# A change to a kernel

A Trainium2 kernel in raw Bass. Each change is traced through the code before it is run; then its result is given, and at the end why.

## The inputs

From the reference program:

~~~python
D_MODEL = 1024
BATCH = 1
SEQ = 1024
DEPTH = 1
DEC_BATCH = 8
DEC_SEQ = 1
PAST_LEN = 4096
PAGE_SIZE = 128
MLA_HEADS = 8
MLA_NOPE = 64
MLA_ROPE = 32
MLA_VDIM = 64
MLA_Q_RANK = 256
MLA_KV_RANK = 128
MLA_SCALE = (MLA_NOPE + MLA_ROPE) ** -0.5
ROPE_THETA = 10000.0
Q_BLOCK = 128
GLA_HEADS = 4
GLA_DK = 64
GLA_DV = 128
GLA_GATE_RANK = 16
GLA_TAU = 16.0
GLA_CHUNK = 64
MLA_WIDTH = MLA_HEADS * MLA_VDIM
GLA_WIDTH = GLA_HEADS * GLA_DV
MIX_WIDTH = MLA_WIDTH + GLA_WIDTH
IN_SPLITS = (MLA_Q_RANK, MLA_KV_RANK, MLA_ROPE, MLA_WIDTH, GLA_HEADS * GLA_DK, GLA_HEADS * GLA_DK, GLA_WIDTH, GLA_GATE_RANK, GLA_WIDTH)
IN_WIDTH = MLA_Q_RANK + MLA_KV_RANK + MLA_ROPE + MLA_WIDTH + 2 * GLA_HEADS * GLA_DK + GLA_WIDTH + GLA_GATE_RANK + GLA_WIDTH
DEEPNORM_ALPHA = (2 * DEPTH) ** 0.25
DEEPNORM_BETA = (8 * DEPTH) ** -0.25
NORM_EPS = 1e-6
kernel_name = "hybrid_mla_gla_deepnorm_adaln_step"
F32 = jnp.float32
~~~

The reference program's inputs, by name, type and shape:

~~~text
x_prompt: float32 [1, 1024, 1024]
x_sample: float32 [8, 1, 1024]
cache_kv_latent: float32 [1, 320, 128, 128]
cache_k_rope: float32 [1, 320, 128, 32]
state_gla: float32 [1, 8, 4, 64, 128]
page_table: int32 [8, 32]
c_prompt: float32 [1, 1024]
c_sample: float32 [8, 1024]
w_ada: float32 [1, 1024, 3072]
b_ada: float32 [1, 3072]
w_in: float32 [1, 1024, 2480]
q_norm_g: float32 [1, 256]
w_uq: float32 [1, 256, 768]
kv_norm_g: float32 [1, 128]
w_uk: float32 [1, 128, 8, 64]
w_uv: float32 [1, 128, 8, 64]
w_gate_up: float32 [1, 16, 256]
b_gate: float32 [1, 256]
gla_norm_g: float32 [1, 4, 128]
w_out: float32 [1, 1024, 1024]
ln_g: float32 [1, 1024]
ln_b: float32 [1, 1024]
~~~

## The kernel

This version passes the check below. Parts that the changes do not touch are left out, as marked.

~~~python
from contextlib import ExitStack
import numpy as np
import concourse.bass as bass
from concourse import mybir
F32 = mybir.dt.float32
F32R = mybir.dt.float32r
I32 = mybir.dt.int32
U8 = mybir.dt.uint8
ALU = mybir.AluOpType
ACT = mybir.ActivationFunctionType
AX_X = mybir.AxisListType.X
P = 128
D = 1024
SEQ = 1024
NB = 8
PAST, PAGE = 4096, 128
H, NOPE, ROPE, VD = 8, 64, 32, 64
QK = NOPE + ROPE
QR, KVR = 256, 128
GH, DK, DV, GR = 4, 64, 128, 16
W_CQ, W_CKV, W_KR, W_GM, W_GQ, W_GK, W_GV, W_GL, W_GG, W_END = (
# ... lines 22 to 24 left out
MLA_SCALE = float(QK) ** -0.5
GLA_SCALE = float(DK) ** -0.5
# ... lines 27 to 34 stand in the diff
SUBS = PAGE // ROWS
PAGES = P // SUBS
# ... lines 37 to 40 left out
CN = 8432
NEG = -1.0e30
LN_EXP_SET = 6
def shape_constants():
# ... lines 45 to 50 left out
    sums = np.zeros((P, LEVELS + 1, P), np.float32)
# ... lines 52 to 60 left out
    low = np.stack([m[32 * g:32 * g + 32, WIDE:, 32 * g:32 * g + 32] for g in range(4)]).reshape(P, -1)
# ... lines 62 to 68 left out
    c["rope"] = np.ascontiguousarray(
        t.reshape(T + 1, P, 2, ROPE).transpose(1, 0, 2, 3)).astype(np.float32)
    fold = np.zeros((P, 32), np.float32)
    for g in range(4):
        for b in range(NB):
# ... lines 74 to 84 stand in the diff
    c["own"] = own
    own8 = np.zeros((NB, NB), np.float32)
    own8[np.arange(NB), np.arange(NB)] = 1
# ... lines 88 to 90 left out
def hybrid_step(nc, a, o):
    with ExitStack() as ctx:
        def sb(name, shape, dt=F32):
            return ctx.enter_context(nc.sbuf_tensor("s_" + name, shape, dt))
        def sem(name):
            return ctx.enter_context(nc.semaphore(name))
        def in_turn(*uses):
            views = []
            for name, shape, dt in uses[:-1]:
# ... lines 100 to 109 stand in the diff
        KTh = kt_buf[0:QK, :].rearrange("p (h s) -> p h s", h=H)
        w_out = kt_buf[:].rearrange("p (k n) -> p k n", k=KT)
        mixT = act_buf
        ident = sb("ident", [P, P])
        after = sb("after", [P, P])
        future = sb("future", [P, P])
        N_PAIRS = (LEVELS - WIDE) * 32
# ... lines 117 to 119 left out
        rope = sb("rope", [P, T + 1, 2, ROPE])
        fold = sb("fold", [P, 32])
        own = sb("own", [P, NB, NB])
# ... lines 123 to 129 stand in the diff
        g_q = sb("g_q", [P, QR])
        g_kv = sb("g_kv", [P, KVR])
# ... lines 132 to 138 stand in the diff
        banks = ctx.enter_context(nc.psum_tensor("banks", [P, 8, 512], F32))
        taken = [0]
        def carve(n, *dims, rows=P, at=None, region=None):
            region = C if region is None else region
            start = taken[0] if at is None else at
            taken[0] = start + n
            v = region[0:rows, start:start + n]
            if len(dims) > 1:
                names = "abcd"[:len(dims)]
                v = v.rearrange(f"p ({' '.join(names)}) -> p {' '.join(names)}",
# ... lines 149 to 177 stand in the diff
        lnss = carve(2)
        rstd = carve(2)
# ... lines 180 to 201 left out
        taken[0] = 0
        sums = carve((LEVELS + 1) * P, region=act_flat)
# ... lines 204 to 206 left out
        taken[0] = 0
# ... lines 208 to 217 left out
        taken[0] = 0
# ... lines 219 to 239 left out
        taken[0] = LAST * LAT
# ... lines 241 to 244 left out
        taken[0] = 0
# ... lines 246 to 256 left out
        idx = ctx.enter_context(nc.sbuf_tensor("s_idx", [P, NSTEPS], I32))
        taken[0] = 0
        state = carve(NB * 2 * DV, NB, 2, DV, region=kt_buf)
        s_kz = carve(NB * 256, NB, 256, rows=NB, region=kt_buf)
        taken[0] = 0
        latT = [carve(4 * 512, 4, 512) for _ in range(2)]
        kroT = [carve(4 * P, 4, P) for _ in range(2)]
# ... lines 264 to 270 stand in the diff
        s_la = carve(256, rows=NB)
# ... lines 272 to 277 left out
        taken[0] = 0
        w_out_hi = carve(KT * D, KT, D, region=z_parts)
        m_hi, m_lo = ([carve(KT * P, KT, P, region=z_parts) for _ in range(2)] for _ in range(2))
        taken[0] = 0
# ... lines 282 to 292 left out
        assert taken[0] <= CN, taken[0]
# ... lines 294 to 301 stand in the diff
        chain_a = sem("chain_a")
        x_transposed = sem("x_transposed")
        x_copied = sem("x_copied")
        c_transposed = sem("c_transposed")
        ada_used = sem("ada_used")
        sproj_part = sem("sproj_part")
# ... lines 308 to 315 stand in the diff
        w_ready = sem("w_ready")
        proj_done = sem("proj_done")
        proj_copied = sem("proj_copied")
        sproj_done = sem("sproj_done")
        sproj_copied = sem("sproj_copied")
        silu_done = sem("silu_done")
# ... lines 322 to 355 left out
        sums_in = sem("sums_in")
# ... lines 357 to 441 left out
        def V(j, h):
            return z[:, j, W_GQ + VD * h:W_GQ + VD * h + VD]
        def gT(i):
# ... lines 445 to 450 stand in the diff
        def hold(eng):
            eng.sem_inc(held, 1)
        CONSTS = [
            (ident[:], a["c_ident"]), (after[:], a["c_after"]),
            (future[:], a["c_future"]), (pairs_f, a["c_pairs"]), (rope[:], a["c_rope"]),
# ... lines 456 to 462 stand in the diff
            (gain[:], a["gla_norm_g"].rearrange("h v -> v h")),
            (g_q[:], a["q_norm_g"].to_broadcast([P, QR])),
            (g_kv[:], a["kv_norm_g"].to_broadcast([P, KVR])),
# ... lines 466 to 511 stand in the diff
                sp.dma_start(o["kr_prompt"][0, 0, P * t:P * t + P, :], kr96[t % 2][:, NOPE:QK]).then_inc(kv_out[t % 2], 16)
                sp.wait_ge(a_copied, 3 * t + 3)
                sp.dma_start(KTh[NOPE:QK, 1:H, P * t:P * t + P],
                             KTh[NOPE:QK, 0:1, P * t:P * t + P].to_broadcast([ROPE, H - 1, P])).then_inc(kr_in, 16)
            sp.wait_ge(S_ready, 2 * T)
            st_p = o["st_prompt"][0, 0].rearrange("(hp par) d e -> par d hp e", par=2)
            for par in range(2):
                sp.dma_start(st_p[par], S[64 * par:64 * par + 64, :, :]).then_inc(S_out, 16)
# ... lines 520 to 547 left out
            with sp.Fori(0, T - 1, 1) as t:
# ... lines 549 to 551 left out
                sp.dma_start(o["y_prompt"][0, bass.ds(t * P, P), :], y_t).then_inc(y_out, 16)
# ... lines 553 to 557 left out
            for s_ in kv_out:
                sp.wait_ge(s_, 16 * T)
        @block.gpsimd
        def _(pool):
# ... lines 562 to 574 stand in the diff
                nc.gpsimd.memset(v, 0.0).then_inc(padded, 1)
            nc.gpsimd.memset(glT, 1.0).then_inc(padded, 1)
            nc.gpsimd.memset(S, 0.0).then_inc(padded, 1)
            nc.gpsimd.memset(attm, 0.0).then_inc(padded, 1)
# ... lines 579 to 595 left out
            def gather(n):
                at = bass.IndirectOffsetOnAxis(ap=idx[:, n:n + 1], axis=0)
# ... lines 598 to 614 left out
            def low_mixed(t, u):
                pool.wait_ge(h_hi_ready, t + (2 * KT + 1))
                hold(pool)
                nc.gpsimd.tensor_tensor(m_lo[u], mixT[:, :, bass.ds(t * P, P)], m_hi[u], ALU.subtract).then_inc(m_staged, 1)
            for t in range(2):
                low_mixed(t, t)
            with pool.Fori(1, T // 2, 1) as j:
                for u in range(2):
# ... lines 623 to 672 stand in the diff
            n_a = 0
            def rms(t):
                n0 = n_a
                nc.scalar.activation(junk[:, 0:QR], z[:, t, W_CQ:W_CKV], ACT.Square, accum_out=ss[:, 0:1]).then_inc(chain_a, 1)
                nc.scalar.activation(junk[:, QR:QR + KVR], z[:, t, W_CKV:W_KR], ACT.Square, accum_out=ss[:, 1:2]).then_inc(chain_a, 1)
                act.wait_ge(chain_a, n0 + 2)
                nc.scalar.activation(lnss[:, 0:1], ss[:, 0:1], ACT.Ln, bias=eps_t[:], scale=1.0 / QR).then_inc(chain_a, 1)
                nc.scalar.activation(lnss[:, 1:2], ss[:, 1:2], ACT.Ln, bias=eps_t[:], scale=1.0 / KVR).then_inc(chain_a, 1)
                act.wait_ge(chain_a, n0 + 4)
# ... lines 682 to 708 left out
            def soft(t):
                n0 = n_a
# ... lines 711 to 715 left out
            def decay(t, c):
                hp, half = c % 2, c // 2
# ... lines 718 to 739 left out
            def o_stats(t):
                n0 = n_a
# ... lines 742 to 797 left out
            for s in range(len(STEPS) + LAG):
                if s < len(STEPS):
# ... lines 800 to 807 left out
                    nc.scalar.activation(Pm[s % 3][:, 0:w], score_bank(s)[:, 0:w], ACT.Exp, bias=nmx[:, s % 4:s % 4 + 1],
                                         scale=MLA_SCALE, accum_out=rsum[:, s % 4:s % 4 + 1]).then_inc(p_ready, 1)
# ... lines 810 to 893 left out
            def deviation(t, rows):
                act.wait_ge(y_var, t + 1)
                nc.scalar.activation(lr[0:rows, 0:1], bag[0:rows, 1:2], ACT.Ln, bias=eps_t[0:rows], scale=1.0).then_inc(chain_a, 1)
                act.wait_ge(chain_a, t + (n_a + 11))
                nc.scalar.activation(lr[0:rows, 1:2], lr[0:rows, 0:1], ACT.Exp, scale=-0.5).then_inc(y_rstd, 1)
            deviation(0, NB)
            deviation(1, P)
            with act.Fori(0, T // 2 - 1, 1) as j:
                for u in range(2):
                    act.wait_ge(y_proj, j * 2 + (u + 3))
                    hold(act)
                    high_mixed(j * 2 + (u + 2), u)
                    deviation(j * 2 + (u + 2), P)
# ... lines 907 to 964 stand in the diff
            dve.wait_ge(padded, 8)
            dve.wait_ge(masks_ready, 1)
            def norm_rows(t):
                n0 = n_d
# ... lines 969 to 1053 left out
            for k in range(-2, T + 1):
# ... lines 1055 to 1058 left out
                if k + 2 < T:
                    n_d = gate_parts(k + 2)
                    n_d = norm_rows(k + 2)
# ... lines 1062 to 1223 left out
            nc.vector.tensor_tensor(selw, wt.unsqueeze(3).to_broadcast([P, NB, SPLITS, 32]),
                                    sel[:].unsqueeze(1).unsqueeze(1).to_broadcast([P, NB, SPLITS, 32]), ALU.mult).then_inc(f_dm, 1)
# ... lines 1226 to 1229 left out
            dve.wait_ge(chain_d, n_d)
# ... lines 1231 to 1233 left out
            nc.vector.tensor_copy(oT_lat, banks[:, 4, 0:256].rearrange("p (f x) -> p f x", f=2)).then_inc(f_dm, 1)
            dve.wait_ge(p_pe, PREP["v"])
# ... lines 1236 to 1242 stand in the diff
            def norm_out(t, rows, gate, bk):
                v = slice(0, rows)
                at = lambda c: t * 5 + (n_d + c)
# ... lines 1246 to 1249 left out
                nc.vector.scalar_tensor_tensor(out=r_t[v], in0=x_t[v], scalar=ALPHA, in1=r_t[v], op0=ALU.mult, op1=ALU.add).then_inc(chain_d, 1)
                dve.wait_ge(chain_d, at(1))
# ... lines 1252 to 1258 left out
                nc.vector.tensor_scalar(y_t[v], r_t[v], bag[v, 0:1], lr[v, 1:2], ALU.subtract, ALU.mult).then_inc(chain_d, 1)
                dve.wait_ge(chain_d, at(4))
                nc.vector.tensor_tensor(y_t[v], y_t[v], g_ln[v], ALU.mult).then_inc(chain_d, 1)
                dve.wait_ge(chain_d, at(5))
                nc.vector.tensor_tensor(y_t[v], y_t[v], b_ln[v], ALU.add).then_inc(y_ready, 1)
            norm_out(0, NB, gateS, 4)
            with dve.Fori(0, T // 2, 1) as j:
                for u in range(2):
                    norm_out(j * 2 + (u + 1), P, gateP, 2 * u)
# ... lines 1268 to 1348 stand in the diff
            pe.wait_ge(padded, 8)
            def latent_rows(t):
# ... lines 1351 to 1355 left out
                nc.tensor.transpose(banks[0:QK, 6, 384:512], kr96[t % 2], ident[:]).then_inc(a_transposed, 1)
# ... lines 1357 to 1380 left out
            def decays(t, c):
                hp, half = c % 2, c // 2
# ... lines 1383 to 1416 left out
            def far_products(t):
# ... lines 1418 to 1424 left out
                for hp in range(2):
                    for blk in range(2):
                        for par in range(2):
                            rows, c0, at = slice(64 * par, 64 * par + 64), P * hp + 64 * blk, 96 - 32 * blk
# ... lines 1429 to 1473 left out
            for k in range(-2, T + 1):
# ... lines 1475 to 1501 left out
                    gated_columns(k - 1)
# ... lines 1503 to 1508 stand in the diff
                hp = p % 4
# ... lines 1510 to 1721 left out
            last.then_inc(sproj_done, 1)
# ... lines 1723 to 1727 left out
            def project_out(t, u, first):
                pe.wait_ge(m_staged, t + 1)
                if not first:
# ... lines 1731 to 1737 stand in the diff
                        for n, (m_, w_) in enumerate(((m_hi, w_out_hi), (m_hi, w_out_lo), (m_lo, w_out_hi))):
                            last = nc.tensor.matmul(banks[:, 2 * u + q, :], m_[u][:, k, :], w_[:, k, 512 * q:512 * q + 512],
# ... lines 1740 to 1778 left out
~~~

## The check

Each version is built for the chip and then run in the instruction-level simulator with its race detector on. The run must end, and the outputs must be finite and agree with the reference within bounds. A version can fail by a data race, a semaphore race, a deadlock, NaN or inf, wrong values, a read of memory that it has not written, or a refusal by the build. The simulator fills memory that was never written with NaN and refuses most reads of bytes that still belong to an earlier tile.

## Change 1, to the kernel above

~~~diff
--- before.py
+++ after.py
@@ -27,8 +27,9 @@
 TAU = 16.0
 T = SEQ // P
 KT = D // P
-CH = 248
-NCH = W_END // CH
+EDGES = (0, 448, 956, 1462, W_GG, W_GG + 256, W_END)
+NCH = len(EDGES) - 1
+HALF = SEQ // 2
 LEVELS = 7
 WIDE = 2
 ROWS = 16
@@ -74,11 +75,12 @@
             fold[32 * g + b, b] = 1
     c["fold"] = fold
     c["sel"] = (r[:, None] % H == np.arange(32)[None, :] % H).astype(np.float32)
-    g1 = np.zeros((64, 2, P + 32), np.float32)
+    g1 = np.zeros((P, 2, P + 32), np.float32)
     for ch in range(2):
-        g1[32 * ch + NB, ch, :P] = 1
-        for b in range(NB):
-            g1[32 * ch + b, ch, P + b] = 1
+        for part in (0, 64):
+            g1[part + 32 * ch + NB, ch, :P] = 1
+            for b in range(NB):
+                g1[part + 32 * ch + b, ch, P + b] = 1
     c["pick"] = g1
     own = np.zeros((P, NB, NB), np.float32)
     own[:, np.arange(NB), np.arange(NB)] = 1
@@ -100,10 +102,13 @@
                 with nc.sbuf_tensor("s_" + name, shape, dt) as v:
                     views.append(v)
             return views + [sb(*uses[-1])]
-        z_parts, z = in_turn(("out_parts", [P, KT * D + 4 * KT * P], F32R), ("z", [P, T, W_END], F32))
-        x_buf, h_hi, w_out_lo, kt_buf = in_turn(("x", [P, KT * SEQ], F32), ("h_hi", [P, KT, SEQ], F32R),
-                                                ("w_out_lo", [P, KT, D], F32R), ("kt", [P, H * SEQ], F32))
-        hT, h_lo, act_buf = in_turn(("hT", [P, KT, SEQ], F32), ("h_lo", [P, KT, SEQ], F32R), ("mixT", [P, KT, SEQ], F32))
+        z_parts, z_r, z = in_turn(("out_parts", [P, KT * D + 4 * KT * P], F32R), ("z_r", [P, T, W_END], F32R),
+                                  ("z", [P, T, W_END], F32))
+        x_buf, h_b, w_out_lo, kt_buf = in_turn(("x", [P, KT * SEQ], F32), ("h_b", [P, 2, KT, HALF], F32R),
+                                               ("w_out_lo", [P, KT, D], F32R), ("kt", [P, H * SEQ], F32))
+        h_a, act_buf = in_turn(("h_a", [P, 2, KT, HALF], F32R), ("mixT", [P, KT, SEQ], F32))
+        h_hi = [h_a[:, 0], h_b[:, 0]]
+        h_lo = [h_a[:, 1], h_b[:, 1]]
         C_parts, C = in_turn(("w_parts", [P, CN], F32R), ("temps", [P, CN], F32))
         zs = sb("zs", [NB, W_END])
         x_all = x_buf[:].rearrange("p (t d) -> p t d", t=T)
@@ -123,7 +128,7 @@
         own8 = sb("own8", [NB, NB])
         sub = sb("sub", [P, 1])
         sel = sb("sel", [P, 32])
-        w_uq = sb("w_uq", [P, 2, H * QK])
+        F, w_uq = in_turn(("front", [P, 2 * H * QK], F32), ("w_uq", [P, 2, H * QK], F32))
         w_uk = sb("w_uk", [P, H * NOPE])
         w_uv = sb("w_uv", [P, H * VD])
         w_gu = sb("w_gu", [GR + 1, GH * DK])
@@ -132,7 +137,7 @@
         b_gt = sb("b_gt", [P, GH * DK])
         g_gla = sb("g_gla", [P, GH * DV])
         gain = sb("gain", [P, GH])
-        modB = sb("modB", [64, 512])
+        modB = sb("modB", [P, 512])
         hsT = sb("hsT", [P, KT, 32])
         eps_t = sb("eps_t", [P, 1])
         mixTs = hsT
@@ -149,29 +154,36 @@
                                 **{k: d for k, d in zip(names, dims)})
             return v
         z_flat = z[:].rearrange("p t n -> p (t n)")
-        NADA = 6
-        ada_ring = [z_flat[:, i * 3 * D:(i + 1) * 3 * D] for i in range(NADA)]
+        ada_ring = [z_flat[:, 2 * D * k:2 * D * k + 2 * D] for k in range(KT)]
+        ada_gate = z[:, :, W_END - D:W_END]
+        H0, L0 = EDGES[1], EDGES[1] + HALF
+        taken[0] = KT * 2 * D
+        c_in = carve(D, rows=9, region=z_flat)
+        modA = carve(512, region=z_flat)
         taken[0] = 0
-        c_in = carve(D, rows=9)
-        c_act = carve(D, rows=9)
-        cT = carve(KT * 32, KT, 32)
-        x_s = carve(D, rows=NB)
-        xsT = carve(KT * NB, KT, NB)
-        b_adaA = carve(512)
-        b_adaB = carve(512)
-        modA = carve(512)
-        shT = carve(KT)
-        scT = carve(KT)
-        shsT = carve(KT * NB, KT, NB)
-        scsT = carve(KT * NB, KT, NB)
-        hs_tmp = carve(KT * NB, KT, NB)
-        pairs_f = carve(N_PAIRS)
-        assert taken[0] <= CN
-        assert taken[0] <= CN - KT * CH
-        w_hi = [carve(KT * CH, KT, CH, at=i * KT * CH, region=C_parts) for i in (0, 2)]
-        w_raw, w_lo = ([carve(KT * CH, KT, CH, at=i, region=reg) for i in (CN - KT * CH, KT * CH)]
-                       for reg in (C, C_parts))
-        zs_part = carve(CH, at=6100)
+        zs_part = carve(EDGES[1], region=F)
+        cT = carve(KT * 32, KT, 32, region=F)
+        xsT = carve(KT * NB, KT, NB, region=F)
+        shT = carve(KT, region=F)
+        scT = carve(KT, region=F)
+        shsT = carve(KT * NB, KT, NB, region=F)
+        scsT = carve(KT * NB, KT, NB, region=F)
+        hs_tmp = carve(KT * NB, KT, NB, region=F)
+        pairs_f = carve(N_PAIRS, region=F)
+        assert taken[0] <= 2 * H * QK
+        h_raw = [z[:, k, H0:L0] for k in range(KT)]
+        x_s = z[0:NB, T - 1, L0 + EDGES[1]:L0 + EDGES[1] + D]
+        assert taken[0] <= 2 * H * QK and KT * 2 * D + D + 512 <= (T - 1) * W_END + L0
+        def in_C(at, c, parts):
+            w = EDGES[c + 1] - EDGES[c]
+            return carve(KT * w, KT, w, at=at, region=C_parts if parts else C)
+        n4 = KT * (EDGES[5] - EDGES[4])
+        A, B = 0, CN - 2 * n4
+        w_hi = [in_C(A, 0, True), z_r[:, :, EDGES[4]:EDGES[4] + EDGES[2] - EDGES[1]], z_r[:, :, EDGES[3]:EDGES[3] + EDGES[3] - EDGES[2]],
+                z_r[:, :, EDGES[4]:EDGES[4] + EDGES[4] - EDGES[3]], in_C(A, 4, True), in_C(B, 5, True)]
+        w_raw, w_lo = ([in_C(B, 0, parts), in_C(B, 1, parts), in_C(A, 2, parts), in_C(B, 3, parts),
+                        in_C(A + n4, 4, parts), in_C(B + n4, 5, parts)] for parts in (False, True))
+        w_lo[0] = z_r[:, :, L0:L0 + EDGES[1]]
         taken[0] = 0
         junk = carve(512)
         ss = carve(2)
@@ -264,7 +276,7 @@
         sq4 = carve(H * 4 * ROPE, H, 4, ROPE, rows=NB)
         s_junk = carve(512, rows=NB)
         s_gl = s_junk
-        pick = carve(2 * (P + 32), 2, P + 32, rows=64)
+        pick = carve(2 * (P + 32), 2, P + 32)
         s_zg = carve(256, rows=NB)
         s_zn = carve(256, rows=NB)
         s_zm = carve(256, rows=NB)
@@ -294,8 +306,11 @@
         const_in = sem("const_in")
         held = sem("held")
         x_in = [sem(f"x_in{i}") for i in range(2)]
-        ada_in = [sem(f"ada_in{i}") for i in range(6)]
-        w_in_in = [sem(f"w_in_in{i}") for i in range(2)]
+        ada_in = [sem(f"ada_in{i}") for i in range(KT)]
+        gate_in = sem("gate_in")
+        gate_used = sem("gate_used")
+        uq_in = sem("uq_in")
+        w_in_in = [sem(f"w_in_in{i}") for i in range(NCH)]
         padded = sem("padded")
         masks_ready = sem("masks_ready")
         chain_d = sem("chain_d")
@@ -308,8 +323,9 @@
         mod_ready = sem("mod_ready")
         modT_done = sem("modT_done")
         hs_ready = sem("hs_ready")
-        hf_ready = sem("hf_ready")
-        hf2_ready = sem("hf2_ready")
+        modT_ready = sem("modT_ready")
+        evac_a = sem("evac_a")
+        evac_d = sem("evac_d")
         h_hi_ready = sem("h_hi_ready")
         h_ready = sem("h_ready")
         w_hi_ready = sem("w_hi_ready")
@@ -445,6 +461,15 @@
             return z[:, i, W_GM:W_GQ].rearrange("p (h s) -> p h s", h=4)
         def score_bank(s):
             return banks[:, 2 * (s % 2):2 * (s % 2) + 2, :].rearrange("p b n -> p (b n)")
+        BY_DVE = (0, 3, 6)
+        BY_ACT = tuple(k for k in range(KT) if k not in BY_DVE)
+        def x_bank(half, k):
+            return (k if k < 7 else 1) if half == 0 else 2 + k % 6
+        def w_parts_ready(c, k):
+            return k + 1 if c == 0 else KT + 2 * (c - 1) + k // 4 + 1
+        def brought(eng, half, k):
+            mine, signal = (BY_DVE, evac_d) if k in BY_DVE else (BY_ACT, evac_a)
+            eng.wait_ge(signal, half * len(mine) + mine.index(k) + 1)
         lat_rows = a["cache_kv_latent"].rearrange("n (s r) d -> (n s) (r d)", r=ROWS)
         kro_rows = a["cache_k_rope"].rearrange("n (s r) d -> (n s) (r d)", r=ROWS)
         block = ctx.enter_context(nc.Block())
@@ -456,7 +481,6 @@
             (near[:], a["c_near"]),
             (own[:], a["c_own"]), (own8[:], a["c_own8"]), (sub[:], a["c_sub"]),
             (sel[:], a["c_sel"]),
-            (w_uq[:], a["w_uq"].rearrange("(k p) n -> p k n", p=P)),
             (w_uk[:], a["w_uk"].rearrange("r h n -> r (h n)")),
             (w_uv[:], a["w_uv"].rearrange("r h n -> r (h n)")),
             (w_gu[0:GR, :], a["w_gate_up"]), (w_gu[GR:GR + 1, :], a["b_gate"]),
@@ -466,46 +490,50 @@
             (b_gt[:], a["b_gate"].to_broadcast([P, GH * DK])),
             (g_gla[:], a["gla_norm_g"].rearrange("h v -> (h v)").unsqueeze(0).to_broadcast([P, GH * DV])),
         ]
-        EARLY = [(fold[:], a["c_fold"]), (c_in[0:NB, :], a["c_sample"]), (c_in[NB:NB + 1, :], a["c_prompt"]),
-                 (x_s[:], a["x_sample"])]
+        EARLY = [(c_in[0:NB, :], a["c_sample"]), (c_in[NB:NB + 1, :], a["c_prompt"]),
+                 (x_s[:], a["x_sample"]), (fold[:], a["c_fold"])]
         for g in range(4):
-            EARLY.append((b_adaA[32 * g:32 * g + 32, :], a["b_ada"][:, 512 * g:512 * g + 512].to_broadcast([32, 512])))
+            EARLY.append((modA[32 * g:32 * g + 32, :], a["b_ada"][:, 512 * g:512 * g + 512].to_broadcast([32, 512])))
         for g in range(2):
-            EARLY.append((b_adaB[32 * g:32 * g + 32, :],
+            EARLY.append((modB[32 * g:32 * g + 32, :],
                           a["b_ada"][:, 2048 + 512 * g:2560 + 512 * g].to_broadcast([32, 512])))
         early_in = sem("early_in")
         ident_in = sem("ident_in")
         N_EARLY, N_CONST = 16 * len(EARLY), 16 * (len(CONSTS) - 1)
-        w_ada = a["w_ada"].rearrange("(k p) n -> k p n", p=P)
+        w_ada = a["w_ada"].rearrange("(k p) n -> p k n", p=P)
         w_in = a["w_in"].rearrange("(k p) n -> p k n", p=P)
         x_p = a["x_prompt"].rearrange("(t p) d -> p t d", p=P)
         @block.sync
         def _(sp):
             for s_ in FROM_ONE:
                 sp.sem_inc(s_, 1)
-            sp.dma_start(CONSTS[0][0], CONSTS[0][1]).then_inc(ident_in, 16)
-            for dst, src in EARLY:
-                sp.dma_start(dst, src).then_inc(early_in, 16)
+            def columns_in(c):
+                sp.dma_start(w_raw[c], w_in[:, :, EDGES[c]:EDGES[c + 1]]).then_inc(w_in_in[c], 16)
+            columns_in(0)
+            for k in range(KT):
+                sp.dma_start(ada_ring[k], w_ada[:, k, 0:2 * D]).then_inc(ada_in[k], 16)
             for half in range(2):
                 for t in range(half * 4, half * 4 + 4):
                     sp.dma_start(x_all[:, t, :], x_p[:, t, :]).then_inc(x_in[half], 16)
-            for k in range(KT):
-                if k >= NADA:
-                    sp.wait_ge(ada_used, k - NADA + 1)
-                sp.dma_start(ada_ring[k % NADA], w_ada[k]).then_inc(ada_in[k % NADA], 16)
-            for c in range(NCH):
-                if c == 1:
-                    sp.wait_ge(h_ready, 2 * KT)
-                    sp.wait_ge(masks_ready, 1)
-                if c >= 2:
-                    sp.wait_ge(proj_done, 8 * (c - 1))
-                sp.dma_start(w_raw[c % 2], w_in[:, :, CH * c:CH * c + CH]).then_inc(w_in_in[c % 2], 16)
-                if c == 0:
-                    with nc.allow_non_contiguous_dma(reason="gains by column"):
-                        for dst, src in CONSTS[1:]:
-                            sp.dma_start(dst, src).then_inc(const_in, 16)
+            sp.wait_ge(modT_done, 1)
+            sp.dma_start(ada_gate, w_ada[:, :, 2 * D:3 * D]).then_inc(gate_in, 16)
+            with nc.allow_non_contiguous_dma(reason="gains by column"):
+                for dst, src in CONSTS[1:]:
+                    sp.dma_start(dst, src).then_inc(const_in, 16)
+            sp.wait_ge(sproj_done, 1)
+            columns_in(1)
+            sp.wait_ge(proj_done, 8)
+            columns_in(2)
+            sp.wait_ge(proj_done, 16)
+            columns_in(3)
+            sp.wait_ge(proj_done, 24)
+            columns_in(4)
+            sp.wait_ge(proj_done, 32)
+            columns_in(5)
+            sp.wait_ge(proj_done, 8 * (NCH - 1) + T // 2)
+            sp.dma_start(sums, a["c_sums"]).then_inc(sums_in, 16)
             sp.wait_ge(proj_done, 8 * NCH)
-            sp.dma_start(sums, a["c_sums"]).then_inc(sums_in, 16)
+            sp.dma_start(w_uq[:], a["w_uq"].rearrange("(k p) n -> p k n", p=P)).then_inc(uq_in, 16)
             for t in range(T):
                 sp.wait_ge(normed, t + 1)
                 sp.dma_start(o["kv_prompt"][0, 0, P * t:P * t + P, :], ckvn[t % 2]).then_inc(kv_out[t % 2], 16)
@@ -562,13 +590,9 @@
             nc.gpsimd.memset(cT, 0.0).then_inc(padded, 1)
             nc.gpsimd.memset(hsT[:], 0.0).then_inc(padded, 1)
             nc.gpsimd.memset(eps_t[:], EPS).then_inc(padded, 1)
-            pool.wait_ge(hs_ready, 1)
-            for k in range(KT):
-                nc.gpsimd.tensor_scalar(hT[:, k, 512:], hT[:, k, 512:], scT[:, k:k + 1], shT[:, k:k + 1],
-                                        ALU.mult, ALU.add).then_inc(hf2_ready, 1)
             pool.wait_ge(const_in, N_CONST)
             nc.gpsimd.tensor_copy(masks[:], pairs_f).then_inc(masks_ready, 1)
-            pool.wait_ge(silu_done, 5)
+            pool.wait_ge(silu_done, 3)
             pool.wait_ge(proj_copied, T * NCH)
             pool.wait_ge(sproj_copied, NCH)
             for v in kr96:
@@ -623,50 +647,71 @@
                     low_mixed(j * 2 + u, u)
         @block.scalar
         def _(act):
+            act.dma_start(CONSTS[0][0], CONSTS[0][1]).then_inc(ident_in, 16)
+            for dst, src in EARLY:
+                act.dma_start(dst, src).then_inc(early_in, 16)
             act.wait_ge(early_in, N_EARLY)
-            nc.scalar.activation(c_act, c_in, ACT.Silu).then_inc(silu_done, 1)
-            def split_w(slot):
-                nc.scalar.activation(w_hi[slot], w_raw[slot], ACT.Copy).then_inc(w_hi_ready, 1)
-            act.wait_ge(c_transposed, 1)
-            act.wait_ge(w_in_in[0], 16)
+            nc.scalar.activation(c_in, c_in, ACT.Silu).then_inc(silu_done, 1)
+            def split_w(c):
+                act.wait_ge(w_in_in[c], 16)
+                for j in range(0, KT, 4):
+                    nc.scalar.activation(w_hi[c][:, j:j + 4, :], w_raw[c][:, j:j + 4, :], ACT.Copy).then_inc(w_hi_ready, 1)
             split_w(0)
-            for n in range(2 * KT):
-                k, half = n % KT, slice(512 * (n // KT), 512 * (n // KT) + 512)
-                if n < KT:
-                    act.wait_ge(hf_ready, n + 1)
-                else:
-                    act.wait_ge(hf2_ready, n - KT + 1)
-                nc.scalar.activation(h_hi[:, k, half], hT[:, k, half], ACT.Copy).then_inc(h_hi_ready, 1)
-            def copy_chunk(c, slot, arrived, func=ACT.Copy):
+            def bring(half, k):
+                act.wait_ge(x_transposed, 2 + KT * half + k)
+                if half == 1:
+                    act.wait_ge(h_ready, k + 1)
+                nc.scalar.activation(h_raw[k], banks[:, x_bank(half, k), :], ACT.Identity, bias=shT[:, k:k + 1],
+                                     scale=scT[:, k:k + 1]).then_inc(evac_a, 1)
+            def high(half, k):
+                brought(act, half, k)
+                nc.scalar.activation(h_hi[half][:, k, :], h_raw[k], ACT.Copy).then_inc(h_hi_ready, 1)
+            act.wait_ge(modT_ready, 2)
+            for half in range(2):
+                bring(half, 1)
+                high(half, 0)
+                bring(half, 2)
+                high(half, 1)
+                high(half, 2)
+                bring(half, 4)
+                high(half, 3)
+                bring(half, 5)
+                high(half, 4)
+                bring(half, 7)
+                for k in range(5, KT):
+                    high(half, k)
+            def copy_samples(c):
+                act.wait_ge(sproj_done, 2 * c + 2)
+                nc.scalar.activation(zs[:, EDGES[c]:EDGES[c + 1]], banks[0:NB, 7, 0:EDGES[c + 1] - EDGES[c]],
+                                     ACT.Silu if c >= NCH - 2 else ACT.Copy).then_inc(sproj_copied, 1)
+            def copy_chunk(c, func=ACT.Copy):
+                n = EDGES[c + 1] - EDGES[c]
                 for t in range(T):
                     act.wait_ge(proj_done, 8 * c + t + 1)
-                    hold(act)
-                    nc.scalar.activation(z[:, t, bass.ds(c * CH, CH)], banks[:, t % 6, 0:CH], func).then_inc(proj_copied, 1)
-                    if t == 2:
-                        act.wait_ge(sproj_done, 2 * c + 2)
-                        hold(act)
-                        nc.scalar.activation(zs[:, bass.ds(c * CH, CH)], banks[0:NB, 7, 0:CH], func).then_inc(sproj_copied, 1)
-                        if arrived is not None:
-                            act.wait_ge(w_in_in[1 - slot], arrived)
-                            split_w(1 - slot)
+                    nc.scalar.activation(z[:, t, EDGES[c]:EDGES[c + 1]], banks[:, t % 6, 0:n], func).then_inc(proj_copied, 1)
+                    if c + 1 < NCH and t == (3 if c == 0 else 2):
+                        split_w(c + 1)
+                    if c == 0 and t == 5:
+                        copy_samples(0)
+                    if c == 1 and t == 0:
+                        copy_samples(1)
+                    if 1 <= c < NCH - 1 and t == 5:
+                        copy_samples(c + 1)
             def silu(c0, c1, chunks):
                 act.wait_ge(proj_copied, T * chunks)
                 act.wait_ge(sproj_copied, chunks)
                 nc.scalar.activation(z[:, :, c0:c1], z[:, :, c0:c1], ACT.Silu).then_inc(silu_done, 1)
                 nc.scalar.activation(zs[:, c0:c1], zs[:, c0:c1], ACT.Silu).then_inc(silu_done, 1)
-            assert NCH % 2 == 0 and (NCH - 2) * CH >= W_GG > (NCH - 3) * CH >= W_GQ
-            copy_chunk(0, 0, 16)
-            with act.Fori(0, (NCH - 4) // 2, 1) as i:
-                for u in range(2):
-                    copy_chunk(i * 2 + (u + 1), 1 - u, i * 16 + 32)
-            silu(W_GM, W_GQ, NCH - 3)
-            for c in range(NCH - 3, NCH):
-                copy_chunk(c, c % 2, 16 * ((c + 1) // 2 + 1) if c + 1 < NCH else None,
-                           ACT.Silu if c >= NCH - 2 else ACT.Copy)
-            silu(W_GG, (NCH - 2) * CH, NCH - 2)
+            assert EDGES[2] >= W_GQ and W_GG == EDGES[4]
+            for c in range(3):
+                copy_chunk(c)
+            silu(W_GM, W_GQ, 3)
+            copy_chunk(3)
+            copy_chunk(4, ACT.Silu)
+            copy_chunk(5, ACT.Silu)
             act.wait_ge(proj_copied, T * NCH)
             act.wait_ge(sproj_copied, NCH)
-            act.wait_ge(silu_done, 5)
+            act.wait_ge(silu_done, 3)
             act.wait_ge(padded, 3)
             act.add_instruction(mybir.InstLoadActFuncSet(name=nc.get_next_instruction_name(), act_func_set_id=LN_EXP_SET,
                                                          ins=[], outs=[]))
@@ -907,58 +952,72 @@
             deviation(T, P)
         @block.vector
         def _(dve):
-            for n in range(2 * KT):
-                k, half = n // 2, n % 2
-                dve.wait_ge(x_transposed, n + 1)
-                nc.vector.tensor_copy(hT[:, k, 512 * half:512 * half + 512], banks[:, n % 4, :]).then_inc(x_copied, 1)
-            dve.wait_ge(x_transposed, 2 * KT + 1)
+            dve.wait_ge(x_transposed, 1)
             nc.vector.tensor_copy(xsT, banks[:, 4, 0:KT * NB].rearrange("p (k b) -> p k b", k=KT)).then_inc(x_copied, 1)
             dve.wait_ge(c_transposed, 1)
             dve.wait_ge(padded, 1)
             nc.vector.tensor_copy(cT[:, :, 0:9], banks[:, 5, 0:KT * 9].rearrange("p (k b) -> p k b", k=KT)).then_inc(x_copied, 1)
+            def low_w(c):
+                for j in range(2):
+                    dve.wait_ge(w_hi_ready, 2 * c + j + 1)
+                    part = slice(4 * j, 4 * j + 4)
+                    nc.vector.tensor_tensor(w_lo[c][:, part, :], w_raw[c][:, part, :], w_hi[c][:, part, :], ALU.subtract).then_inc(w_ready, 1)
+            for k in range(KT):
+                dve.wait_ge(w_hi_ready, k // 4 + 1)
+                dve.wait_ge(ada_used, min(KT, (k * W_END + L0 + EDGES[1] - 1) // (2 * D) + 1))
+                nc.vector.tensor_tensor(w_lo[0][:, k, :], w_raw[0][:, k, :], w_hi[0][:, k, :], ALU.subtract).then_inc(w_ready, 1)
             dve.wait_ge(ada_used, KT)
-            nc.vector.tensor_tensor(modA, banks[:, 6, :], b_adaA, ALU.add).then_inc(mod_ready, 1)
-            nc.vector.tensor_tensor(modB[:], banks[0:64, 7, :], b_adaB[0:64, :], ALU.add).then_inc(mod_ready, 1)
+            dve.wait_ge(early_in, N_EARLY)
+            nc.vector.tensor_tensor(modA, banks[:, 6, :], modA, ALU.add).then_inc(mod_ready, 1)
             dve.wait_ge(modT_done, 1)
-            mt = banks[:, 0, :].rearrange("p (s g r) -> p s g r", s=4, g=4)
+            mt = banks[:, 7, :].rearrange("p (s g r) -> p s g r", s=4, g=4)
             kv = lambda t_: t_.rearrange("p (g s) -> p g s", g=2)
-            nc.vector.tensor_copy(kv(shT), mt[:, :, 0:2, NB].rearrange("p s g -> p g s")).then_inc(chain_d, 1)
-            nc.vector.tensor_scalar(kv(scT), mt[:, :, 2:4, NB].rearrange("p s g -> p g s"), 1.0, None, ALU.add).then_inc(chain_d, 1)
-            for g in range(2):
-                nc.vector.tensor_copy(shsT[:, 4 * g:4 * g + 4, :], mt[:, :, g, 0:NB]).then_inc(chain_d, 1)
-                nc.vector.tensor_scalar(scsT[:, 4 * g:4 * g + 4, :], mt[:, :, 2 + g, 0:NB], 1.0, None, ALU.add).then_inc(chain_d, 1)
-            dve.wait_ge(chain_d, 6)
-            dve.wait_ge(x_copied, 2 * KT + 1)
-            nc.vector.tensor_tensor(hs_tmp, xsT, scsT, ALU.mult).then_inc(chain_d, 1)
-            dve.wait_ge(chain_d, 7)
-            dve.wait_ge(padded, 2)
-            nc.vector.tensor_tensor(hsT[:, :, 0:NB], hs_tmp, shsT, ALU.add).then_inc(hs_ready, 1)
-            def low_parts(n):
-                k, half = n % KT, slice(512 * (n // KT), 512 * (n // KT) + 512)
-                dve.wait_ge(h_hi_ready, n + 1)
-                if n >= KT:
-                    dve.wait_ge(hf2_ready, n - KT + 1)
-                nc.vector.tensor_tensor(h_lo[:, k, half], hT[:, k, half], h_hi[:, k, half], ALU.subtract).then_inc(h_ready, 1)
-            def fold_chunk(c, slot):
+            nc.vector.tensor_copy(kv(shT), mt[:, :, 0:2, NB].rearrange("p s g -> p g s")).then_inc(modT_ready, 1)
+            nc.vector.tensor_scalar(kv(scT), mt[:, :, 2:4, NB].rearrange("p s g -> p g s"), 1.0, None, ALU.add).then_inc(modT_ready, 1)
+            dve.wait_ge(modT_ready, 2)
+            def bring(half, k):
+                dve.wait_ge(x_transposed, 2 + KT * half + k)
+                if half == 1:
+                    dve.wait_ge(h_ready, k + 1)
+                    dve.wait_ge(h_hi_ready, k + 1)
+                nc.vector.tensor_scalar(h_raw[k], banks[:, x_bank(half, k), :], scT[:, k:k + 1], shT[:, k:k + 1],
+                                        ALU.mult, ALU.add).then_inc(evac_d, 1)
+            def low(half, k):
+                dve.wait_ge(h_hi_ready, KT * half + k + 1)
+                if half == 1:
+                    dve.wait_ge(x_transposed, 1 + 2 * KT)
+                nc.vector.tensor_tensor(h_lo[half][:, k, :], h_raw[k], h_hi[half][:, k, :], ALU.subtract).then_inc(h_ready, 1)
+            for half in range(2):
+                bring(half, 0)
+                if half == 0:
+                    for g in range(2):
+                        nc.vector.tensor_copy(shsT[:, 4 * g:4 * g + 4, :], mt[:, :, g, 0:NB]).then_inc(chain_d, 1)
+                        nc.vector.tensor_scalar(scsT[:, 4 * g:4 * g + 4, :], mt[:, :, 2 + g, 0:NB], 1.0, None, ALU.add).then_inc(chain_d, 1)
+                low(half, 0)
+                bring(half, 3)
+                low(half, 1)
+                low(half, 2)
+                bring(half, 6)
+                for k in range(3, KT):
+                    low(half, k)
+                if half == 0:
+                    dve.wait_ge(chain_d, 4)
+                    dve.wait_ge(x_copied, 1)
+                    nc.vector.tensor_tensor(hs_tmp, xsT, scsT, ALU.mult).then_inc(chain_d, 1)
+                    dve.wait_ge(chain_d, 5)
+                    dve.wait_ge(padded, 2)
+                    nc.vector.tensor_tensor(hsT[:, :, 0:NB], hs_tmp, shsT, ALU.add).then_inc(hs_ready, 1)
+            dve.wait_ge(gate_used, 1)
+            nc.vector.tensor_tensor(modB[0:64], banks[0:64, 7, :], modB[0:64], ALU.add).then_inc(mod_ready, 1)
+            nc.vector.tensor_copy(modB[64:P], banks[64:P, 7, :]).then_inc(mod_ready, 1)
+            for c in range(NCH):
+                n = EDGES[c + 1] - EDGES[c]
                 dve.wait_ge(sproj_done, 2 * c + 1)
-                nc.vector.tensor_copy(zs_part, banks[:, 6, 0:CH]).then_inc(sproj_part, 1)
-                dve.wait_ge(w_hi_ready, c + 1)
-                nc.vector.tensor_tensor(w_lo[slot], w_raw[slot], w_hi[slot], ALU.subtract).then_inc(w_ready, 1)
-            for n in range(KT):
-                nc.vector.tensor_scalar(hT[:, n, 0:512], hT[:, n, 0:512], scT[:, n:n + 1], shT[:, n:n + 1],
-                                        ALU.mult, ALU.add).then_inc(hf_ready, 1)
-                if n > 1:
-                    low_parts(n - 2)
-                if n == 4:
-                    fold_chunk(0, 0)
-            for n in range(KT - 2, 2 * KT):
-                low_parts(n)
-            with dve.Fori(0, (NCH - 2) // 2, 1) as i:
-                for u in range(2):
-                    fold_chunk(i * 2 + (u + 1), 1 - u)
-            fold_chunk(NCH - 1, 1)
-            n_d = 7
-            dve.wait_ge(silu_done, 5)
+                nc.vector.tensor_copy(zs_part[:, 0:n], banks[:, 6, 0:n]).then_inc(sproj_part, 1)
+                if c > 0:
+                    low_w(c)
+            n_d = 5
+            dve.wait_ge(silu_done, 3)
             dve.wait_ge(proj_copied, T * NCH)
             dve.wait_ge(sproj_copied, NCH)
             dve.wait_ge(const_in, N_CONST)
@@ -1236,7 +1295,7 @@
             nc.vector.tensor_tensor(mixTs[:, 0:4, 0:NB], banks[:, 1, 0:32].rearrange("p (k b) -> p k b", k=4), s_gmT, ALU.mult).then_inc(f_mix, 1)
             dve.wait_ge(sproj_done, 2 * NCH + 1)
             for k in range(KT):
-                dve.wait_ge(w_hi_ready, NCH + k + 1)
+                dve.wait_ge(w_hi_ready, 2 * NCH + k + 1)
                 nc.vector.tensor_tensor(w_out_lo[:, k, :], w_out[:, k, :], w_out_hi[:, k, :], ALU.subtract).then_inc(w_ready, 1)
             dve.wait_ge(ln_in, 32)
             dve.wait_ge(gate_bc, 5)
@@ -1268,81 +1327,109 @@
         @block.tensor
         def _(pe):
             pe.wait_ge(ident_in, 16)
-            for n in range(2 * KT):
-                k, half = n // 2, n % 2
-                if n < 2:
-                    pe.wait_ge(x_in[half], 64)
-                if n >= 4:
-                    pe.wait_ge(x_copied, n - 3)
-                for t in range(4):
-                    last = nc.tensor.transpose(banks[:, n % 4, P * t:P * t + P],
-                                               x_all[:, 4 * half + t, P * k:P * k + P], ident[:])
-                last.then_inc(x_transposed, 1)
             pe.wait_ge(early_in, N_EARLY)
             for k in range(KT):
                 last = nc.tensor.transpose(banks[:, 4, NB * k:NB * k + NB], x_s[:, P * k:P * k + P], ident[0:NB, 0:NB])
             last.then_inc(x_transposed, 1)
             pe.wait_ge(silu_done, 1)
             for k in range(KT):
-                last = nc.tensor.transpose(banks[:, 5, 9 * k:9 * k + 9], c_act[:, P * k:P * k + P], ident[0:9, 0:9])
+                last = nc.tensor.transpose(banks[:, 5, 9 * k:9 * k + 9], c_in[:, P * k:P * k + P], ident[0:9, 0:9])
             last.then_inc(c_transposed, 1)
-            pe.wait_ge(x_copied, 2 * KT + 2)
+            pe.wait_ge(x_copied, 2)
             for k in range(KT):
-                pe.wait_ge(ada_in[k % NADA], 16 * (k // NADA + 1))
-                for ch in range(6):
-                    g = ch % 4
-                    last = nc.tensor.matmul(banks[32 * g:32 * g + 32, 6 + ch // 4, :], cT[:, k, :],
-                                            ada_ring[k % NADA][:, 512 * ch:512 * ch + 512],
+                pe.wait_ge(ada_in[k], 16)
+                for ch in range(4):
+                    last = nc.tensor.matmul(banks[32 * ch:32 * ch + 32, 6, :], cT[:, k, :], ada_ring[k][:, 512 * ch:512 * ch + 512],
                                             start=(k == 0), stop=(k == KT - 1))
                 last.then_inc(ada_used, 1)
-            pe.wait_ge(mod_ready, 2)
+            pe.wait_ge(mod_ready, 1)
             for s_ in range(4):
-                last = nc.tensor.transpose(banks[:, 0, P * s_:P * s_ + P], modA[:, P * s_:P * s_ + P], ident[:])
+                last = nc.tensor.transpose(banks[:, 7, P * s_:P * s_ + P], modA[:, P * s_:P * s_ + P], ident[:])
             last.then_inc(modT_done, 1)
-            def samples_part(slot):
+            def rows_transposed(half, k):
+                if (half, k) == (0, 7):
+                    brought(pe, 0, 1)
+                if half == 1 and k >= 6:
+                    brought(pe, 1, k - 6)
+                for t in range(4):
+                    last = nc.tensor.transpose(banks[:, x_bank(half, k), P * t:P * t + P],
+                                               x_all[:, 4 * half + t, P * k:P * k + P], ident[:])
+                last.then_inc(x_transposed, 1)
+            def gate_columns():
+                pe.wait_ge(gate_in, 16)
+                brought(pe, 1, 5)
+                for kk in range(4):
+                    for par in range(2):
+                        for ch in range(2):
+                            g = 2 * par + ch
+                            last = nc.tensor.matmul(banks[32 * g:32 * g + 32, 7, :], cT[:, 2 * kk + par, :],
+                                                    ada_gate[:, 2 * kk + par, 512 * ch:512 * ch + 512], start=(kk == 0), stop=(kk == 3))
+                last.then_inc(gate_used, 1)
+            def samples_part(c):
+                if c == 0:
+                    pe.wait_ge(hs_ready, 1)
+                    brought(pe, 1, 4)
+                else:
+                    pe.wait_ge(w_in_in[c], 16)
+                    pe.wait_ge(sproj_part, c)
                 for kk in range(2):
                     for g in range(4):
-                        last = nc.tensor.matmul(banks[32 * g:32 * g + 32, 6, 0:CH], hsT[:, 4 * kk + g, :],
-                                                w_raw[slot][:, 4 * kk + g, :], start=(kk == 0), stop=(kk == 1))
+                        last = nc.tensor.matmul(banks[32 * g:32 * g + 32, 6, 0:EDGES[c + 1] - EDGES[c]], hsT[:, 4 * kk + g, :],
+                                                w_raw[c][:, 4 * kk + g, :], start=(kk == 0), stop=(kk == 1))
                 last.then_inc(sproj_done, 1)
-            def chunk(c, slot, peeled, arrived):
-                pe.wait_ge(w_ready, c + 1)
+            def samples_fold(c):
+                pe.wait_ge(sproj_part, c + 1)
+                if c == 0:
+                    pe.wait_ge(mod_ready, 3)
+                else:
+                    pe.wait_ge(sproj_copied, c)
+                n = EDGES[c + 1] - EDGES[c]
+                nc.tensor.matmul(banks[0:32, 7, 0:n], fold[:], zs_part[:, 0:n], start=True, stop=True).then_inc(sproj_done, 1)
+            def rows_projected(c, t):
+                half, n0 = t // 4, P * (t % 4)
+                if c == 0:
+                    if t in (2, 3):
+                        brought(pe, 1, t + 4)
+                    if t == 4:
+                        pe.wait_ge(h_ready, 2 * KT)
+                    if t >= 6:
+                        pe.wait_ge(proj_copied, t - 5)
+                elif t < 2:
+                    pe.wait_ge(proj_copied, 8 * c + t - 1)
+                elif t < 6:
+                    pe.wait_ge(proj_copied, 8 * c + t - 7)
+                else:
+                    pe.wait_ge(proj_copied, 8 * c + t - 5)
+                for k in range(KT):
+                    if t == 0:
+                        pe.wait_ge(w_ready, w_parts_ready(c, k))
+                    if c == 0 and t == 0:
+                        pe.wait_ge(h_ready, k + 1)
+                    for n, (h_, w_) in enumerate(((h_hi, w_hi), (h_hi, w_lo), (h_lo, w_hi))):
+                        last = nc.tensor.matmul(banks[:, t % 6, 0:EDGES[c + 1] - EDGES[c]], h_[half][:, k, n0:n0 + P], w_[c][:, k, :],
+                                                start=(k == 0 and n == 0), stop=(k == KT - 1 and n == 2))
+                last.then_inc(proj_done, 1)
+            pe.wait_ge(x_in[0], 64)
+            for k in range(KT):
+                rows_transposed(0, k)
+            for c in range(NCH):
                 for t in range(T):
-                    if peeled and t == T // 2:
-                        pe.wait_ge(h_ready, 2 * KT)
-                    if peeled:
-                        if t >= 6:
-                            pe.wait_ge(proj_copied, t - 5)
-                    elif t < 2:
-                        pe.wait_ge(proj_copied, 8 * c + t - 1)
-                    elif t < 6:
-                        pe.wait_ge(proj_copied, 8 * c + t - 7)
-                    else:
-                        pe.wait_ge(proj_copied, 8 * c + t - 5)
-                    for k in range(KT):
-                        if peeled and t == 0:
-                            pe.wait_ge(h_ready, k + 1)
-                        for n, (h_, w_) in enumerate(((h_hi, w_hi), (h_hi, w_lo), (h_lo, w_hi))):
-                            last = nc.tensor.matmul(banks[:, t % 6, 0:CH], h_[:, k, P * t:P * t + P],
-                                                    w_[slot][:, k, :], start=(k == 0 and n == 0),
-                                                    stop=(k == KT - 1 and n == 2))
-                    last.then_inc(proj_done, 1)
-                    if t == 0:
-                        pe.wait_ge(sproj_part, c + 1)
-                        if not peeled:
-                            pe.wait_ge(sproj_copied, c)
-                        nc.tensor.matmul(banks[0:32, 7, 0:CH], fold[:], zs_part, start=True, stop=True).then_inc(sproj_done, 1)
-                    if t == 2 and arrived is not None:
-                        pe.wait_ge(w_in_in[1 - slot], arrived)
-                        samples_part(1 - slot)
-            pe.wait_ge(hs_ready, 1)
-            pe.wait_ge(w_in_in[0], 16)
-            samples_part(0)
-            chunk(0, 0, True, 16)
-            with pe.Fori(0, (NCH - 2) // 2, 1) as i:
-                for u in range(2):
-                    chunk(i * 2 + (u + 1), 1 - u, False, i * 16 + 32)
-            chunk(NCH - 1, 1, False, None)
+                    rows_projected(c, t)
+                    if c == 0 and t == 0:
+                        pe.wait_ge(x_in[1], 64)
+                        pe.wait_ge(hs_ready, 1)
+                        for k in range(KT):
+                            rows_transposed(1, k)
+                    if c == 0 and t == 2:
+                        gate_columns()
+                    if c == 0 and t == 3:
+                        samples_part(0)
+                    if c == 0 and t == 4:
+                        samples_fold(0)
+                    if c + 1 < NCH and t == (5 if c == 0 else 2):
+                        samples_part(c + 1)
+                    if c + 1 < NCH and t == (7 if c == 0 else 4):
+                        samples_fold(c + 1)
             pe.wait_ge(proj_copied, T * NCH)
             pe.wait_ge(sproj_copied, NCH)
             pe.wait_ge(const_in, N_CONST)
@@ -1503,6 +1590,7 @@
                 if 0 <= k + 1 < T:
                     latent_values(k + 1)
             pe.wait_ge(e_ready, 5 * T)
+            pe.wait_ge(uq_in, 16)
             q_proj(0, 0)
             def products(p):
                 i = STEPS[2 * p][0]
@@ -1731,7 +1819,7 @@
                     pe.wait_ge(y_read, t + 1)
                 for k in range(KT):
                     if first and t == 0:
-                        pe.wait_ge(w_ready, NCH + k + 1)
+                        pe.wait_ge(w_ready, w_parts_ready(NCH - 1, KT - 1) + k + 1)
                         if k == KT // 2:
                             samples_sum()
                     for q in range(2):
~~~

### Trace

1. Hunks in order.
- `EDGES` gives widths 448, 508, 506, 506, 256, 256, so NCH=6.
- `pick` and `modB` grow to 128 rows.
- z gains the F32R alias `z_r`. h becomes `h_a`/`h_b`, with `h_b` over x. `F` (1536 floats) aliases `w_uq`.
- The carves put ada, c_in and modA in z. zs_part, cT, xsT, the modulation vectors and `pairs_f` go to F. The weight slots sit in C and z_r.
- New semaphores: gate_in, gate_used, uq_in, modT_ready, evac_a, evac_d. Helpers: `x_bank`, `brought`, `w_parts_ready`.
- w_uq leaves CONSTS, and the sync stream is rewritten, losing its `masks_ready` wait.
- The pool stream loses the hT work. The scalar, vector and tensor streams are rewritten, and silu_done now ends at 3.
- w_out waits are recounted, and PE waits on uq_in.

2. Do the z carves collide while live? W_END is 2480. The ada ring is 0..16384, c_in 16384..17408, modA 17408..17920. `h_raw[7]` is 17808..18320 and overlaps modA. Its writer waits `modT_ready` 2, which follows modT_done, after PE read modA. x_s is 18768..19792 and `w_lo[0]` row 7 is 18320..18768, so they are disjoint. For row k of `w_lo[0]` the wait is min(8, (2480k+1407)//2048+1): k=0 gives 1, k=3 gives 5, k=6 gives 8. Each covers the last ring entry touched. ada_gate (columns 1456..2480) overwrites x_s, c_in and ring bytes only after `sp.wait_ge(modT_done, 1)`, which follows all those PE reads.

3. Can x be overwritten by h_b too early? The hi half of h_b is floats 0..4095, rows t=0..3 of x. `high(1,k)` follows an evacuation that waited x_transposed >= 10, when all half-0 transposes are done (1+8=9). The lo half overlies t=4..7, and `dve.wait_ge(x_transposed, 1 + 2 * KT)` is 17, the last one.

4. PSUM banks. Half 0 uses banks 0..6, then 1 for k=7, after `brought(pe, 0, 1)`. Bank 6 was freed by mod_ready 1. Half 1 uses 2..7, 2, 3; PE waited hs_ready, which the vector stream reaches after low(0,7), so every half-0 bank is evacuated. k=6 and k=7 wait brought 0 and 1. Projection t=2,3 waits brought 6,7; t=4 waits h_ready 16; bank 7 waits brought(1,5) in gate_columns; bank 6 waits brought(1,4). No open bank pair remains.

5. Does the modulation stay right? Gate partials for par 0 and 1 land on rows 0..63 and 64..127; bias is added only in `modB[0:64]`. `pick` has ones in both halves, so its contraction sums both. Concurrent groups occupy separate quadrants, and the Trainium skill's PSUM page makes groups in different quadrants independent. mod_ready reaches 3 as `samples_fold(0)` needs.

6. Weight slots. B=8432-4096=4336. Chunk 1 raw ends at 4336+4064=8400, chunk 2 ends at 4048, and chunk 5 ends at exactly 8432. `w_lo[c]` for c>0 is in place over w_raw; low_w(c) follows `sproj_done` 2c+1, so samples_part has finished reading, and w_hi_ready covers the scalar read. columns_in(2) needs proj_done 8, columns_in(3) 16, columns_in(5) 32: the overlaid slots are finished. w_hi[1] at z columns 1968..2476 follows w_in_in[1], hence sproj_done 1, hence gate_columns. w_hi[2] (1462..1968) is overwritten by chunk 3 output only after chunk 2.

7. Is there a cycle? Chunk 0: the scalar stream at t=3 waits for columns 1, which need sproj_done 1, issued by PE after its own t=3. PE gets there using proj_copied only from t>=6. At t=5 PE takes samples_part(1), then at t=6 needs proj_copied 1. The scalar stream after split_w(1) proceeds to t=5 and copy_samples(0), satisfied by fold(0) at PE t=4. fold(1) at t=7 needs sproj_copied 1. Middle chunk c=2: part(3) at t=2, fold(3) at t=4, copy_samples(3) at t=5, value 8. Last: fold(5) in c=4, value 12. w_ready totals 8+10=18, matching w_parts_ready(5,7)=18. w_hi_ready totals 12. No cycle.

8. F space: 448+256+64+8+8+64+64+64+160=1136 of 1536. `zs_part` is only 448 wide, yet `zs_part[:, 0:n]` takes n=508 at c=1. If the view runs on, columns 448..508 fall in cT, whose last read is gate_columns, before gate_used; that would be harmless. If slicing is clipped or checked, the copy has unequal shapes or is refused. The printed lines do not show how a view slice past its end behaves, so this stays a possible build refusal.

9. Who orders the F reuse by w_uq? The sync stream does `sp.wait_ge(proj_done, 8 * NCH)` and then `sp.dma_start(w_uq[:], ...)`, writing F 0..1536. `pairs_f` is F 976..1136. It is written by the DMA from `CONSTS[1:]` (const_in), and read by pool in `nc.gpsimd.tensor_copy(masks[:], pairs_f).then_inc(masks_ready, 1)`. For zs_part, cT and hs_tmp, PE's chain through sproj_part, hs_ready and gate_used covers the last uses. For pairs_f, the sync stream must have pool's copy, as by masks_ready, in its past.

10. Search for that edge. The old stream had `sp.wait_ge(masks_ready, 1)` before chunk 1; it is removed and not replaced. PE before proj_done 48 waits ident_in, early_in, silu_done, x_copied, x_in, ada_in, evac_a, evac_d, gate_in, w_in_in, hs_ready, h_ready, w_ready, sproj_part, sproj_copied, proj_copied and mod_ready; its `const_in` wait comes after the loop. The scalar stream waits `padded` only after copying. The vector stream waits padded 1 and 2, pool memsets before the masks copy; its const_in and `masks_ready` waits come after the chunk loop. Thus no path leads from the pool copy to the w_uq DMA.

11. Could queue order close it? Both DMAs are issued by the sync engine, but the Trainium skill's DMA page says completion is not FIFO per issuing engine and only the completion semaphore orders a dependent DMA. It would not order the pool's read anyway. So the w_uq write is unordered with the pool read of F 976..1136. In time the constants land long before, so values would likely be right, but the race is there on every schedule.

12. Sums DMA: proj_done 44 means t=0..3 of chunk 5 are done, so h_a is free for its 1024 floats. w_uq's reader waits `uq_in` 16 before q_proj. Neither adds a fault.

13. Weighing: the unordered reuse of pairs_f bytes by w_uq is certain from the printed lines. The narrow zs_part view could stop the build earlier, but that depends on slicing behaviour not shown. The forecast is a data race report at the w_uq load.

Verdict before the run: it fails with a data race (chance of passing: 10 in 100).

### Result

The version was refused by the build.

~~~text
IndexError: slice (Some(0), Some(508), None) for dimension 1 is out of range [0, 448] for [128, 448]
  line 1864, in kernel: hybrid_step(nc, args, outs)
  line 953, in hybrid_step: @block.vector
  line 1016, in _: nc.vector.tensor_copy(zs_part[:, 0:n], banks[:, 6, 0:n]).then_inc(sproj_part, 1)
~~~

## Trying a fix

Step 8 found it: `zs_part` is 448 columns and `zs_part[:, 0:n]` asks for 508 at c=1. The carve must hold the widest chunk. Steps 9 and 10 found the missing `masks_ready` wait before the `w_uq` load, which the same patch restores.

~~~diff
--- before.py
+++ after.py
@@ -162,5 +162,5 @@
         modA = carve(512, region=z_flat)
         taken[0] = 0
-        zs_part = carve(EDGES[1], region=F)
+        zs_part = carve(max(EDGES[c + 1] - EDGES[c] for c in range(NCH)), region=F)
         cT = carve(KT * 32, KT, 32, region=F)
         xsT = carve(KT * NB, KT, NB, region=F)
@@ -534,4 +534,5 @@
             sp.dma_start(sums, a["c_sums"]).then_inc(sums_in, 16)
             sp.wait_ge(proj_done, 8 * NCH)
+            sp.wait_ge(masks_ready, 1)
             sp.dma_start(w_uq[:], a["w_uq"].rearrange("(k p) n -> p k n", p=P)).then_inc(uq_in, 16)
             for t in range(T):
~~~

The view becomes 508 wide, so every chunk slice fits, and the total in `F` rises from 1136 to 1196 of 1536. The pool copy needs only `const_in`, whose loads the sync stream issues earlier, so the added wait closes no cycle and orders both uses of `pairs_f` before the load. The remaining risk is a race or a wrong value in rewritten streams that the refusal hid, or in a left-out reader; a pass is more likely than not. Chance of passing: 77 in 100.

The patched version passed the check.

The run confirms that the wider view builds and that the patched version passes; it was not run on a chip. It does not test the `masks_ready` wait alone, so that hunk is unproven, though no other printed wait orders the pair. The patch cures the slice fault. It costs 60 more columns of `F` and lets the `w_uq` load wait for pool's copy. The wait could also stand before `columns_in(1)`.

## Why change 1 failed

The deciding rule comes from the message: a slice of a view is checked against that view's own shape, even where the tensor beneath it is larger. Before the change every chunk had the one width `CH`, and `zs_part = carve(CH, at=6100)` had it too, so the copy could not ask for more than the view held.

On a chip. The build refuses this version, so no program exists and nothing reaches a chip.

The trace in hindsight. Step 8 had the exact widths, then left the fault open as depending on unseen slicing behaviour, and step 13 ranked it below the race. A build error comes before any simulated race, so the slice should have led the forecast. The assumption left unchecked was that a view might run on past its declared shape.

Steps 9 to 11 name a second fault, the `w_uq` load unordered with `tensor_copy(masks[:], pairs_f)`. The patched version has the missing wait, but no run showed the race or tested that wait by itself.

To carry over. When a loop over equal chunks becomes a loop over unequal ones, compare every view sliced by the chunk width with the widest chunk, and rank an out-of-range slice ahead of any run-time fault, since the build meets it first.
